# A change to a kernel

A Trainium2 kernel in raw Bass. Each change is traced through the code before it is run; then its result is given, and at the end why.

## The inputs

From the reference program:

~~~python
D_MODEL = 1024
BATCH = 1
SEQ = 512
DEPTH = 2
CHUNK = 64
D_RWKV = D_MODEL // 2
HEAD_SIZE = 64
N_HEADS = D_RWKV // HEAD_SIZE
D_DECAY_LORA = max(32, int(round(1.8 * D_MODEL ** 0.5 / 32)) * 32)
D_AAA_LORA = max(32, int(round(1.8 * D_MODEL ** 0.5 / 32)) * 32)
D_MV_LORA = max(32, int(round(0.7 * D_MODEL ** 0.5 / 32)) * 32)
D_GATE_LORA = max(32, int(round(0.6 * D_MODEL ** 0.8 / 32)) * 32)
D_POOL = D_MODEL // 2
POOL_WINDOWS = (2, 4, 8, 16)
N_POOL_GROUPS = len(POOL_WINDOWS)
POOL_GROUP = D_POOL // N_POOL_GROUPS
D_FF = ((8 * D_MODEL // 3 + 255) // 256) * 256
N_SHIFT = 3 * D_RWKV + D_DECAY_LORA + D_AAA_LORA + D_GATE_LORA
N_IN = N_SHIFT + D_POOL + 2 * D_MODEL
N_MOD = 6 * D_MODEL
EPS_RMS = 1e-6
EPS_GN = 64e-5
GRID_W = 64
PLE_DIM = 256
EPS = 1e-6
GLA_HEADS = 4
GLA_DK = 128
GLA_DV = 256
GLA_KEY = GLA_HEADS * GLA_DK
GLA_VAL = GLA_HEADS * GLA_DV
GLA_RANK = 16
GLA_TAU = 16.0
GLA_CHUNK = 64
ATTN_HEADS = 8
ATTN_KV_HEADS = 2
HEAD_DIM = 128
def setup_inputs(seed=0):
    out = dict(first_inputs(seed))
    for name, value in second_inputs(seed + 1).items():
        if name != "x":
            out[name + "_2"] = value
    return out
def setup_inputs(seed=0):
    import zlib
    import numpy as np
    out = dict(_drawn_inputs(seed))
    spreads = {}
    factors = {'mu_v': 2.956,
     'w_up': 4.793,
     'a0': 4.62,
     'v0': 5.582,
     'lnx_b': 8.0,
     'g_q_norm_2': 8.0,
     'g_k_norm_2': 8.0}
    for name, (base, spread) in spreads.items():
        noise = np.random.default_rng([zlib.crc32(name.encode()), seed]).standard_normal(out[name].shape)
        drawn = base * np.exp(spread * noise) if base else spread * noise
        out[name] = __import__('jax').numpy.asarray(drawn.astype(out[name].dtype))
    for name, factor in factors.items():
        out[name] = (out[name] * factor).astype(out[name].dtype)
    return out
~~~

## The kernel

This version passes the check below. Parts that the changes do not touch are left out, as marked.

~~~python
from contextlib import ExitStack
import numpy as np
import concourse.bass as bass
from concourse import mybir
F32 = mybir.dt.float32
F32R = mybir.dt.float32r
ALU = mybir.AluOpType
ACT = mybir.ActivationFunctionType
AX = mybir.AxisListType
P = 128
T = 512
NCH = T // P
D = 1024
DT = D // P
DEPTH = 2
SLAB = 16
D_R = 512
ZPAD = 8
RT = D_R // P
HEAD = 64
NH = D_R // HEAD
HID = 2816
HT = HID // P
HALF = HT // 2
# ... lines 25 to 30 left out
GDV = 256
# ... lines 32 to 34 left out
LEVELS = (1, 2, 4, 8, 16, 32, 64)
# ... lines 36 to 50 left out
NCOL = 2 * W1C + 8 + 2 * W2C
K_ID, K_ONES, K_HEADS, K_ROT, K_STRICT, K_INCL, K_INCLREV, K_LEVEL = 0, 1, 2, 3, 4, 5, 6, 7
# ... lines 53 to 55 left out
class Signals:
    def __init__(self, nc, ctx, known):
        self.nc, self.ctx, self.known = nc, ctx, known
        self.sems, self.count, self.at = {}, {}, {}
    def sem(self, name):
        if name not in self.sems:
            self.sems[name] = self.ctx.enter_context(self.nc.semaphore(name))
            self.count[name] = 0
        return self.sems[name]
    def passed(self, name, key=None, by=1):
        self.sem(name)
        self.count[name] += by
        if key is not None:
            self.at[(name, key)] = self.count[name]
# ... lines 70 to 76 stand in the diff
        place = [nc.sbuf_base + (-nc.sbuf_base) % 64]
        def fixed(name, shape, dt=F32):
            o = place[0]
            place[0] += (int(np.prod(shape[1:])) * 4 + 31) // 32 * 32
            return nc.alloc_sbuf_tensor_at(name, shape, dt, offset=o)
# ... lines 82 to 87 left out
        col = fixed("col", [P, NCOL])
        kst = fixed("kst", [P, NK, P])
        inv_cnt = fixed("inv_cnt", [P, 4, 16])
        sml = fixed("sml", [P, 4, 512])
# ... lines 92 to 102 stand in the diff
            o = arena + int(kb * 1024)
            assert o + int(np.prod(shape[1:])) * 4 <= nc.sbuf_usable_end, name
            return nc.alloc_sbuf_tensor_at(name, shape, dt, offset=o)
# ... lines 106 to 120 left out
        mt = [ar(f"mt{g}", 68 + 2 * g, [P, 4, P]) for g in range(2)]
        mi = [ar(f"mi{g}", 72 + 2 * g, [P, 4, P]) for g in range(2)]
        gm = [ar(f"gm{g}", 76 + 2 * g, [P, 4, P]) for g in range(2)]
# ... lines 124 to 137 left out
        yb_hi = ar("yb_hi", 16, [P, 4, T], F32R)
# ... lines 139 to 155 stand in the diff
        rope_t = ar("rope_t", 0, [P, 2, T])
# ... lines 157 to 176 left out
        gate_st2 = ar("gate_st2", 0, [P, T])
# ... lines 178 to 203 left out
        slabs = []
        slab_end = {}
        jobs = {}
# ... lines 207 to 213 stand in the diff
            kind, l, m = job
# ... lines 215 to 217 left out
        sem, count, passed = sig.sem, sig.value, sig.passed
        def done(job):
            pool, n, _, _ = jobs[job]
            return sem(f"{pool}_done"), n + 1
        def bank_of(job):
            return psum[jobs[job][2]]
        def bank_read(job):
            return sem(f"bank{jobs[job][2]}_read")
        def turn(job):
# ... lines 227 to 232 stand in the diff
            seen = set()
            def begin(name, pool):
                n = used[pool]
                first, banks = BANKS[pool]
                b, uses = first + n % banks, n // banks
                if uses:
                    pe.wait_ge(sem(f"bank{b}_read"), uses)
                else:
                    sem(f"bank{b}_read")
                used[pool] += 1
                jobs[name] = (pool, n, b, uses)
                return psum[b]
            def done_sem(name):
                return sem(f"{jobs[name][0]}_done")
            def close(name):
                closed[name] = len(closed)
                for s in touched:
                    slab_end[s] = done(name)
                touched.clear()
# ... lines 252 to 278 left out
            def group(members, ready):
                banks = [begin(name, "lin") for name, _, _, _ in members]
                for k in range(DT):
                    pe.wait_ge(sem(ready(k)[0]), count(*ready(k)))
                    seen.add(ready(k))
                    for (name, matrix, l, m), bank in zip(members, banks):
# ... lines 285 to 288 left out
                        if k == DT - 1:
                            ins.then_inc(done_sem(name), 1)
# ... lines 291 to 294 left out
            def fill(n):
                for at in range(side["at"], min(side["at"] + n, DT * len(side["jobs"]))):
# ... lines 297 to 305 left out
                    if k == DT - 1:
# ... lines 307 to 326 stand in the diff
                    pe.wait_ge(sem(ready[0]), count(*ready))
                pe.matmul(bank[:], kst[:, which, :], src, start=True, stop=True).then_inc(done_sem(name), 1)
                close(name)
# ... lines 330 to 355 left out
            def wkv_chunk(l, c):
# ... lines 357 to 385 left out
                for v in range(1, len(LEVELS)):
                    last = v == len(LEVELS) - 1
                    for g in range(2):
# ... lines 389 to 396 left out
                        ins.then_inc(done_sem(name), 1)
                        close(name)
                    for g in range(2):
# ... lines 400 to 402 left out
                        if not last:
# ... lines 404 to 418 stand in the diff
                name = ("w0", l, c)
                bank = begin(name, "aux")
# ... lines 421 to 429 left out
                ins.then_inc(done_sem(name), 1)
# ... lines 431 to 435 left out
                for g in range(2):
                    pe.wait_ge(*moved(("mamt", l, c, g, len(LEVELS) - 1)))
# ... lines 438 to 444 left out
                if c < NCH - 1:
# ... lines 446 to 452 left out
                    ins.then_inc(done_sem(name), 1)
# ... lines 454 to 463 left out
                ins.then_inc(done_sem(name), 1)
# ... lines 465 to 473 stand in the diff
                for d in range(RT):
                    for name, rows, ready in ((("zw", l, d), slice(0, 64), ("tanh_ready", l)),
# ... lines 476 to 478 left out
                        pe.matmul(bank[:], sml[rows, 0, d * P:(d + 1) * P], wa[rows, :],
                                            start=True, stop=True).then_inc(done_sem(name), 1)
                        close(name)
                    if l:
                        name = ("zv", l, d)
                        bank = begin(name, "aux")
                        pe.wait_ge(sem("ps_ready"), count("ps_ready", (l, M_GLV)))
# ... lines 486 to 503 stand in the diff
                side_jobs([(("p", l, M_POOL + d), "w_in", l, M_POOL + d) for d in range(4)]
                          + [((n, l, m), "w_in", l, m0 + m) for m in range(DT) for n, m0 in (("ga", M_GA), ("gb", M_GB))])
# ... lines 506 to 508 left out
                for d in range(RT):
# ... lines 510 to 517 left out
                    pe.matmul(bank[:], sml[0:32, 2, d * P:(d + 1) * P], gl_s[0:32, 1, :],
                                        start=False, stop=True).then_inc(done_sem(name), 1)
                    close(name)
                for d in range(4):
# ... lines 522 to 524 left out
                    pe.matmul(bank[:], sml[:, 3, d * P:(d + 1) * P], zp[:, d, 16:528],
                                        start=True, stop=True).then_inc(done_sem(name), 1)
                    close(name)
                fill(4 * DT * (2 * DT + 4))
                for m in range(DT):
                    projection(("pa", l, m), "proj_a", l, m, lambda i: ("split_ready", ("ya", l, i)),
                               kt=RT, hi=ya_hi, lo=ya_lo)
                    projection(("pb", l, m), "proj_b", l, m, lambda i: ("split_ready", ("yb", l, i)),
                               kt=4, hi=yb_hi, lo=yb_lo)
# ... lines 534 to 539 stand in the diff
                for f in range(2):
                    for m in range(HALF):
                        mm = f * HALF + m
                        if mm > 1:
# ... lines 544 to 552 stand in the diff
                                   kt=HALF, hi=hid_hi, lo=hid_lo, k0=f * HALF)
            for l in range(DEPTH):
                block1(l)
            norm_sum(("nf", 0))
            def token_major(name, l, matrix, m0):
# ... lines 558 to 560 left out
                for t in range(NCH):
# ... lines 562 to 570 left out
                    ins.then_inc(done_sem(name + (t,)), 1)
# ... lines 572 to 650 left out
            def block2(l):
# ... lines 652 to 728 left out
                for f in range(2):
                    for m in range(HALF):
                        mm = f * HALF + m
# ... lines 732 to 751 left out
        def _(act):
            af = act.activation
            def load_small(l, which):
                act.dma_start(sml[:], small[l + 2 * which]).then_inc(sem("small_in"), 16)
                passed("small_in", (("b1", "b2")[which], l), by=16)
# ... lines 757 to 763 stand in the diff
            act.wait_ge(sem("c_ready"), passed("c_ready", 0))
            load_small(0, 0)
            act.wait_ge(sem("eps_ready"), count("eps_ready", 0))
            def col1(l, name, i):
                o = l * W1C + C1[name] + i
                return col[:, o:o + 1]
# ... lines 770 to 806 left out
            def gates_before(job, stage):
                while stored[0] < len(side_order) and closed[side_order[stored[0]]] < closed[job]:
                    gate = side_order[stored[0]]
                    act.wait_ge(*done(gate))
                    if stored[0]:
                        act.wait_ge(sem("gate_out"), 16 * stored[0])
                    ins = af(stage[:], bank_of(gate)[:], ACT.Copy if gate[0] == "p" else ACT.Sigmoid)
                    ins.then_inc(bank_read(gate), 1)
                    act.wait_ge(bank_read(gate), turn(gate))
                    act.dma_start(spilled(gate), stage[:]).then_inc(sem("gate_out"), 16)
                    passed("gate_out", gate, by=16)
                    stored[0] += 1
# ... lines 819 to 829 left out
            def block1(l):
# ... lines 831 to 928 left out
                act.wait_ge(sem("split_ready"), count("split_ready", ("ya", l, RT - 1)))
                for d in range(4):
                    job = ("pool", l, d)
                    if d >= 2:
                        act.wait_ge(sem("split_ready"), count("split_ready", ("yb", l, d - 2)))
# ... lines 934 to 940 left out
                for m in range(DT):
                    if m >= 2:
                        act.wait_ge(sem("split_ready"), count("split_ready", ("mx", l, m - 2)))
# ... lines 944 to 949 stand in the diff
                for f in range(2):
                    for m in range(HALF):
                        mm = f * HALF + m
                        job = (tag + "g", l, mm)
                        if mm >= 2:
                            act.wait_ge(sem("split_ready"), count("split_ready", (hid, l, (mm - 2) // HALF, (mm - 2) % HALF)))
                        act.wait_ge(*done(job))
                        af(hs[mm % 2][:, 0, :], bank_of(job)[:], ACT.Silu).then_inc(bank_read(job), 1)
# ... lines 958 to 962 left out
            def gla_in(l, h):
# ... lines 964 to 976 left out
                if h >= 2:
                    act.wait_ge(sem("split_ready"), count("split_ready", ("go", l, 2 * (h - 2) + 1)))
                for j in range(2):
# ... lines 980 to 982 left out
                    af(sg[h % 2][:, j, :], bank_of(job)[:], ACT.Silu).then_inc(bank_read(job), 1)
                    act.wait_ge(bank_read(job), turn(job))
            def gla_decay(l, h):
                flat = lambda t: t[:].rearrange("p c t -> p (c t)")
# ... lines 987 to 995 left out
                for i in range(2):
# ... lines 997 to 1002 stand in the diff
                    af(la[i][:], ln[i][:], ACT.Exp, scale=s).then_inc(sem("scalar_step"), 1)
# ... lines 1004 to 1055 left out
                act.wait_ge(sem("split_ready"), count("split_ready", ("go", l, DT - 1)))
# ... lines 1057 to 1093 left out
                act.wait_ge(sem("split_ready"), count("split_ready", ("ao", l, DT - 1)))
# ... lines 1095 to 1105 left out
                        act.wait_ge(sem("split_ready"), count("split_ready", ("h2", l, (mm - 2) // HALF, (mm - 2) % HALF)))
# ... lines 1107 to 1134 left out
        def _(dve):
            tt, ts, stt = dve.tensor_tensor, dve.tensor_scalar, dve.scalar_tensor_tensor
# ... lines 1137 to 1142 left out
                    ins.then_inc(sem("vector_step"), 1)
                    dve.wait_ge(sem("vector_step"), passed("vector_step"))
            dve.wait_ge(sem("const_in"), 64)
            def col1(l, name, i, n=1):
                o = l * W1C + C1[name] + i
                return col[:, o:o + n]
# ... lines 1149 to 1152 left out
                dve.tensor_copy(hi, src).then_inc(sem("vector_step"), 1)
                dve.wait_ge(sem("vector_step"), passed("vector_step"))
                tt(lo, src, hi.bitcast(F32), ALU.subtract).then_inc(sem("split_ready"), 1)
                dve.wait_ge(sem("split_ready"), passed("split_ready", key))
            def square_sum(src, first, key=None):
                if first:
                    tt(ssq[:], src, src, ALU.mult).then_inc(sem("vector_step"), 1)
                    dve.wait_ge(sem("vector_step"), passed("vector_step"))
                else:
                    tt(sqt[:], src, src, ALU.mult).then_inc(sem("vector_step"), 1)
                    dve.wait_ge(sem("vector_step"), passed("vector_step"))
# ... lines 1164 to 1168 left out
                        ins.then_inc(sem("vector_step"), 1)
                        dve.wait_ge(sem("vector_step"), passed("vector_step"))
            def inv_root(job, buf):
                dve.wait_ge(*moved(job))
                dve.reciprocal(buf, buf).then_inc(sem("vector_step"), 1)
                dve.wait_ge(sem("vector_step"), passed("vector_step"))
            def spread_root(key):
                dve.wait_ge(*moved(("norm", key)))
                dve.reciprocal(root4[:], root4[:]).then_inc(sem("vector_step"), 1)
                dve.wait_ge(sem("vector_step"), passed("vector_step"))
# ... lines 1179 to 1183 left out
            def normed_inputs(key, scale_of, shift_of=None):
                job = ("rs", key)
                rs = spread_root(key)
                for i in range(DT + 1):
# ... lines 1188 to 1195 left out
                    if i:
# ... lines 1197 to 1199 left out
                        if shift_of:
                            ins = stt(in_lo[:, j, :], nts[j % 2][:], shift_of(j), hi, ALU.add, ALU.subtract)
                        else:
# ... lines 1203 to 1217 stand in the diff
                ins = stt(gsc[:, 0:8], mod[:, 8:16], 1.0, col1(l, "norm1_g", 0, 8), ALU.add, ALU.mult)
                ins.then_inc(sem("vector_step"), 1)
                dve.wait_ge(sem("vector_step"), passed("vector_step"))
                ts(omk[:, 0:4], col1(l, "k_a", 0, 4), -1.0, 1.0, ALU.mult, ALU.add).then_inc(sem("vector_step"), 1)
                dve.wait_ge(sem("vector_step"), passed("vector_step"))
                ts(omk[:, 4:8], col1(l, "lnx_g", 0, 4), -1.0, None, ALU.mult).then_inc(sem("vector_step"), 1)
                dve.wait_ge(sem("vector_step"), passed("vector_step"))
# ... lines 1225 to 1230 left out
                        ins.then_inc(sem("vector_step"), 1)
                        dve.wait_ge(sem("vector_step"), passed("vector_step"))
                normed_inputs(("n1", l), lambda i: gsc[:, i:i + 1], lambda i: mod[:, i:i + 1])
                def shift(m, n, dst):
                    dve.wait_ge(*moved(("p", l, m)))
                    z = zbuf[n % 2]
                    tt(dst, z[:, ZPAD - 1:ZPAD - 1 + T], z[:, ZPAD:ZPAD + T], ALU.subtract).then_inc(sem("vector_step"), 1)
                    dve.wait_ge(sem("vector_step"), passed("vector_step"))
                    stt(dst, dst, col1(l, "mu", m), z[:, ZPAD:ZPAD + T], ALU.mult, ALU.add).then_inc(sem("ps_ready"), 1)
                    dve.wait_ge(sem("ps_ready"), passed("ps_ready", (l, m)))
# ... lines 1241 to 1251 stand in the diff
                    ins = ts(qr[:, d, 0, :], k_f[:, d, :], col1(l, "k_k", d), None, ALU.mult)
                    ins.then_inc(sem("vector_step"), 1)
                    dve.wait_ge(sem("vector_step"), passed("vector_step"))
# ... lines 1255 to 1257 left out
                    ins.then_inc(sem("vector_step"), 1)
                    dve.wait_ge(sem("vector_step"), passed("vector_step"))
                    tt(k_f[:, d, :], k_f[:, d, :], nv[:], ALU.mult).then_inc(sem("vector_step"), 1)
                    dve.wait_ge(sem("vector_step"), passed("vector_step"))
                    for c in range(NCH):
                        cs = slice(c * P, (c + 1) * P)
                        dve.tensor_tensor_scan(lcum[:, d, cs], kst[:, K_ONES, :], sgw[:, d, cs], 0.0,
                                                  ALU.mult, ALU.add).then_inc(sem("vector_step"), 1)
                        dve.wait_ge(sem("vector_step"), passed("vector_step"))
                    lcd = lcum[:, d, :].rearrange("p (c t) -> p c t", c=NCH)
                    dve.tensor_copy(lmid[:, d, :], lcd[:, :, 63]).then_inc(sem("vector_step"), 1)
                    dve.wait_ge(sem("vector_step"), passed("vector_step"))
                    ins = tt(lcd, lcd, lmid[:, d, :].unsqueeze(2).to_broadcast([P, NCH, P]), ALU.subtract)
                    ins.then_inc(sem("vector_step"), 1)
                    dve.wait_ge(sem("vector_step"), passed("vector_step"))
# ... lines 1273 to 1279 stand in the diff
                dve.wait_ge(sem("vector_step"), passed("vector_step"))
                dve.memset(sscal[:, :, NCH - 1:NCH], 0.0).then_inc(sem("lcum_ready"), 1)
                dve.wait_ge(sem("lcum_ready"), passed("lcum_ready", l))
                for d in range(RT):
                    inv = tmp[:, d, :]
                    dve.wait_ge(*moved(("kk", l, d)))
                    ts(inv, inv, 1e-12, None, ALU.max).then_inc(sem("vector_step"), 1)
                    dve.wait_ge(sem("vector_step"), passed("vector_step"))
                    dve.reciprocal(inv, inv).then_inc(sem("vector_step"), 1)
                    dve.wait_ge(sem("vector_step"), passed("vector_step"))
                    tt(qr[:, d, 0, :], qr[:, d, 0, :], inv, ALU.mult).then_inc(sem("vector_step"), 1)
                    dve.wait_ge(sem("vector_step"), passed("vector_step"))
                    tt(b_f[:, d, :], b_f[:, d, :], qr[:, d, 0, :], ALU.mult).then_inc(sem("vector_step"), 1)
                    dve.wait_ge(sem("vector_step"), passed("vector_step"))
                    dve.wait_ge(sem("decay_ready"), count("decay_ready", (l, d)))
                    tt(qr[:, d, 0, :], qr[:, d, 0, :], sgw[:, d, :], ALU.mult).then_inc(sem("vector_step"), 1)
                    dve.wait_ge(sem("vector_step"), passed("vector_step"))
                    r = qr[:, d, 1, :]
                    shift(M_R + d, 7 + d, r)
                    stt(tmp[:, d, :], r, col1(l, "r_k", d), k_f[:, d, :], ALU.mult, ALU.mult).then_inc(sem("rk_ready"), 1)
# ... lines 1300 to 1306 stand in the diff
                    tt(k_f[:, d, :], k_f[:, d, :], lcum[:, d, :], ALU.mult).then_inc(sem("vector_step"), 1)
                    dve.wait_ge(sem("vector_step"), passed("vector_step"))
                    if l:
                        shift(M_V + d, 11 + d, nv[:])
                        tt(v_f[:, d, :], v_f[:, d, :], nv[:], ALU.subtract).then_inc(sem("vector_step"), 1)
                        dve.wait_ge(sem("vector_step"), passed("vector_step"))
                        tt(v_f[:, d, :], v_f[:, d, :], gate_v[:, d, :], ALU.mult).then_inc(sem("vector_step"), 1)
                        dve.wait_ge(sem("vector_step"), passed("vector_step"))
                        tt(v_f[:, d, :], v_f[:, d, :], nv[:], ALU.add).then_inc(sem("vector_step"), 1)
# ... lines 1316 to 1321 stand in the diff
                    job = ("rk", l, d)
# ... lines 1323 to 1328 left out
                for d in range(RT):
# ... lines 1330 to 1332 left out
                    stt(y, bank_of(job)[:], 1.0 / HEAD, y, ALU.mult, ALU.subtract).then_inc(bank_read(job), 1)
# ... lines 1334 to 1337 left out
                    tt(y, y, yr[d % 2][:], ALU.mult).then_inc(sem("vector_step"), 1)
                    dve.wait_ge(sem("vector_step"), passed("vector_step"))
                    ins = ts(y, y, omk[:, 4 + d:5 + d], col1(l, "lnx_b", d), ALU.mult, ALU.add)
                    ins.then_inc(sem("vector_step"), 1)
                    dve.wait_ge(sem("vector_step"), passed("vector_step"))
                    tt(y, y, bonus[:, d, :], ALU.add).then_inc(sem("vector_step"), 1)
                    dve.wait_ge(sem("vector_step"), passed("vector_step"))
# ... lines 1345 to 1352 left out
                for m in range(DT):
# ... lines 1354 to 1359 left out
                    tt(mt_[0][:], mt_[0][:], mt_[1][:], ALU.add).then_inc(sem("vector_step"), 1)
                    dve.wait_ge(sem("vector_step"), passed("vector_step"))
# ... lines 1362 to 1369 left out
                ins = stt(gsc[:, 8:16], mod[:, 32:40], 1.0, col1(l, "norm2_g", 0, 8), ALU.add, ALU.mult)
                ins.then_inc(sem("vector_step"), 1)
                dve.wait_ge(sem("vector_step"), passed("vector_step"))
# ... lines 1373 to 1378 stand in the diff
                        dve.wait_ge(*moved(("fg", l, mm)))
                        job = ("fu", l, mm)
                        h = hs[mm % 2]
                        dve.wait_ge(*done(job))
                        tt(h[:, 1, :], h[:, 0, :], bank_of(job)[:], ALU.mult).then_inc(bank_read(job), 1)
# ... lines 1384 to 1391 stand in the diff
                        ins = stt(x[:, m, :], bank_of(job)[:], gate2[:, m:m + 1], x[:, m, :], ALU.mult, ALU.add)
# ... lines 1393 to 1397 left out
            def wkv_chunk(l, c):
                pair = kst[:, K_STRICT:K_INCL + 1, :]
# ... lines 1400 to 1410 left out
                            ins.then_inc(sem("vector_step"), 1)
                            dve.wait_ge(sem("vector_step"), passed("vector_step"))
                for g in range(2):
                    ins = tt(mt[g][:], units[:, 4 * g:4 * g + 4, 0, :], four(K_LEVEL), ALU.mult)
                    ins.then_inc(sem("vector_step"), 1)
                    dve.wait_ge(sem("vector_step"), passed("vector_step"))
                    tt(mt[g][:], four(K_ID), mt[g][:], ALU.subtract).then_inc(sem("mt_ready"), 1)
                    dve.wait_ge(sem("mt_ready"), passed("mt_ready", (l, c, g)))
                for v in range(1, len(LEVELS)):
# ... lines 1420 to 1423 left out
                    for g in range(2):
                        flat = lambda t: t[:].rearrange("p j t -> p (j t)")
                        if v < len(LEVELS) - 1:
                            job = ("mam", l, c, g, v)
# ... lines 1428 to 1439 stand in the diff
                    dve.wait_ge(*done(job))
# ... lines 1441 to 1451 left out
                            ins.then_inc(sem("vector_step"), 1)
                            dve.wait_ge(sem("vector_step"), passed("vector_step"))
# ... lines 1454 to 1458 left out
            def pool_windows(l):
                dve.wait_ge(*done(("y", l, NCH - 1)))
                dve.memset(zp[:, :, 0:16], 0.0).then_inc(sem("vector_step"), 1)
                dve.wait_ge(sem("vector_step"), passed("vector_step"))
                for i in range(2):
                    dve.memset(zs[i][:, 0:16], 0.0).then_inc(sem("vector_step"), 1)
                    dve.wait_ge(sem("vector_step"), passed("vector_step"))
                for d, win in enumerate(WINDOWS):
                    dve.wait_ge(sem("zp_in"), count("zp_in", (l, 3)))
                    src, span, n = zp[:, d, :], 1, 0
                    while span < win:
# ... lines 1470 to 1473 left out
                        src, span, n = dst, 2 * span, n + 1
# ... lines 1475 to 1540 left out
            def gla_core(l, h):
# ... lines 1542 to 1570 left out
                for n in range(NCH - 1):
# ... lines 1572 to 1574 left out
                    for i in range(2):
                        part = bank[:, i * GDV:(i + 1) * GDV]
                        c = n if i == 0 else NCH - 2 - n
                        src = part
                        if n:
# ... lines 1580 to 1586 left out
                            src = gs[i][:, n, :]
# ... lines 1588 to 1646 left out
            def block2(l):
# ... lines 1648 to 1708 left out
                for f in range(2):
                    for m in range(HALF):
                        mm = f * HALF + m
# ... lines 1712 to 1739 left out
        def _(pool):
            for s in range(len(slabs)):
# ... lines 1742 to 1747 left out
                pool.tensor_tensor(w_lo[j][:], raw[j][:], w_hi[j][:].bitcast(F32), ALU.subtract).then_inc(
# ... lines 1749 to 1772 stand in the diff
            for i in range(DT):
                sp.wait_ge(sem("x_done"), count("x_done", i))
                sp.dma_start(out[:, i, :], x[:, i, :]).then_inc(sem("out_stored"), 16)
            sp.wait_ge(sem("out_stored"), 16 * DT)
        return {**sig.at}, slabs
def constants():
# ... lines 1779 to 1796 left out
    rope = np.ascontiguousarray(np.stack([np.cos(full), np.sin(full)], 1).astype(f))
# ... lines 1798 to 1800 left out
def columns(vectors):
    parts = []
    for v in vectors:
        v = np.asarray(v).reshape(-1)
        parts.append(np.pad(v, (0, -v.size % P)).reshape(-1, P).T)
    return np.concatenate(parts, 1)
def kernel(**inputs):
# ... lines 1808 to 1810 left out
    mats, rope, cnt = constants()
    feature_major = lambda t: np.ascontiguousarray(t.T.reshape(-1, P, t.shape[0]).transpose(1, 0, 2))
    z = lambda *s: np.zeros(s, np.float32)
    cols, small = [], []
# ... lines 1815 to 1837 left out
    for l in range(DEPTH):
# ... lines 1839 to 1845 left out
        small.append(np.concatenate([up[:, None], feature_major(a["p_2"][l, 0]), z(P, 1, 512)], 1))
# ... lines 1847 to 1853 stand in the diff
        counts, slabs = emit(nc, known, *args)
        return nc, counts, slabs
    _, counts, slabs = build(None, 400)
    nc, _, slabs = build(counts, len(slabs))
    stream = np.zeros((len(slabs), P, SLAB, P), np.float32)
# ... lines 1859 to 1866 stand in the diff
    r = run_bass_kernel_spmd(nc, [arrays], core_ids=[0])
    got = r.results[0]["out"]
    return np.ascontiguousarray(got.transpose(2, 1, 0).reshape(1, T, D))
~~~

## The check

Each version is built for the chip and then run in the instruction-level simulator with its race detector on. The run must end, and the outputs must be finite and agree with the reference within bounds. A version can fail by a data race, a semaphore race, a deadlock, NaN or inf, wrong values, a read of memory that it has not written, or a refusal by the build. The simulator fills memory that was never written with NaN and refuses most reads of bytes that still belong to an earlier tile.

## Change 1, to the kernel above

~~~diff
--- before.py
+++ after.py
@@ -70,7 +70,7 @@
         return self.count[name]
     def value(self, name, key):
         return self.known[(name, key)] if self.known else 1
-def emit(nc, known, wstream, ada_slabs, xT, cT, cols, consts, rope, inv_count, small, out):
+def emit(nc, known, wstream, ada_slabs, xT, c_rows, cols, consts, rope, inv_count, small, out):
     with ExitStack() as ctx:
         sig = Signals(nc, ctx, known)
         psum = [ctx.enter_context(nc.psum_tensor(f"psum{i}", [P, 512], F32)) for i in range(8)]
@@ -92,11 +92,9 @@
         mod = fixed("mod", [P, 48])
         gsc = fixed("gsc", [P, 16])
         omk = fixed("omk", [P, 8])
-        c_act = fixed("c_act", [P, 8])
         gate2 = fixed("gate2", [P, 8])
         root4 = fixed("root4", [P, NCH])
         eps = fixed("eps", [P, 4])
-        ada_of = lambda mm: (2 * mm,) if mm < HT - 1 else (2 * mm, 2 * mm + 2, 2 * mm + 4)
         order1 = [M_WA, M_GL, M_GLV] + [m + d for m in (M_K, M_R, M_V) for d in range(RT)]
         arena = place[0]
         def ar(name, kb, shape, dt=F32):
@@ -139,17 +137,19 @@
         yb_lo = ar("yb_lo", 24, [P, 4, T], F32R)
         mx_lo = ar("mx_lo", 0, [P, DT, T], F32R)
         mx_hi = ar("mx_hi", 68, [P, DT, T], F32R)
-        ssq = ar("ssq", 86, [P, T])
-        sqt = ar("sqt", 88, [P, T])
-        diag = ar("diag", 90, [P, NCH, P])
-        nt = ar("nt", 92, [P, T])
+        ssq = ar("ssq", 86.25, [P, T])
+        sqt = ar("sqt", 88.25, [P, T])
+        diag = ar("diag", 90.25, [P, NCH, P])
+        nt = ar("nt", 92.25, [P, T])
         sq_ = [ssq, sqt]
         nts = [nt, sqt]
         gin = [[ar(f"gin{i}{j}", 40 + 4 * i + 2 * j, [P, T]) for j in range(2)] for i in range(2)]
         mt_ = [ar(f"mt_{i}", 48 + 2 * i, [P, T]) for i in range(2)]
-        ada_first = [ar(f"ada_first{i}", 8 * i, [P, SLAB, P]) for i in range(8)]
-        ada_0 = [ar(f"ada_0{i}", kb, [P, SLAB, P]) for i, kb in enumerate((32, 40, 82.25))]
-        ada_1 = [ar(f"ada_1{i}", kb, [P, SLAB, P]) for i, kb in enumerate((24, 72))]
+        c_act = ar("c_act", 82.25, [P, D])
+        ada_buf = {kb: ar(f"ada_at{kb}", kb, [P, 2, D]) for kb in (0, 8, 16, 24, 32, 40, 48, 56, 72)}
+        ada_order = ([(0, m, 8 * m) for m in range(8)] + [(0, 8 + m, 32 if m in (0, 2, 4, 6, 8, 10, 12) else 40)
+                                                              for m in range(16)]
+                     + [(1, m, (24, 72)[m % 2]) for m in range(24)])
         hid_hi = ar("hid_hi", 0, [P, HALF, T], F32R)
         hid_lo = ar("hid_lo", 40, [P, HALF, T], F32R)
         hs = [ar(f"hs{i}", 64 + 4 * i, [P, 2, T]) for i in range(2)]
@@ -207,7 +207,7 @@
         used = {"lin": 0, "bg": 0, "aux": 0}
         BANKS = {"lin": (0, 3), "bg": (3, 1), "aux": (4, 4)}
         closed = {}
-        ada_at = []
+        ada_issue = {}
         cursor = {"slab": None, "at": SLAB}
         spill = nc.dram_tensor("spill", (36 * DEPTH, P, T), F32).ap()
         def spilled(job):
@@ -227,6 +227,8 @@
             return jobs[job][3] + 1
         def moved(job):
             return bank_read(job), turn(job)
+        def half(t, b, second):
+            return t.rearrange("p (n s b) -> p n s b", s=2, b=b)[:, :, second, :]
         block = ctx.enter_context(nc.Block())
         @block.tensor
         def _(pe):
@@ -307,20 +309,6 @@
                         ins.then_inc(done_sem(name), 1)
                         close(name)
                     side["at"] = at + 1
-            def ada(l, m0, slots):
-                name = ("ada", l, m0)
-                n = len(ada_at)
-                buf = slots[(m0 // 2) % len(slots)]
-                ada_at.append((buf, l, m0, len(slabs)))
-                bank = begin(name, "lin")
-                pe.wait_ge(sem(f"ada_in{n % 8}"), 16 * (n // 8 + 1))
-                pe.wait_ge(sem("c_ready"), count("c_ready", 0))
-                for j in range(2):
-                    for k in range(DT):
-                        ins = pe.matmul(bank[:, j:j + 1], buf[:, DT * j + k, :], c_act[:, k:k + 1],
-                                        start=(k == 0), stop=(k == DT - 1))
-                ins.then_inc(done_sem(name), 1)
-                close(name)
             def ones_sum(name, src, which, ready=None):
                 bank = begin(name, "aux")
                 if ready:
@@ -404,15 +392,15 @@
                             name = ("mam", l, c, g, v)
                             bank = begin(name, "aux")
                             for j in range(4):
-                                ins = pe.matmul(bank[:, j * P:(j + 1) * P], mt[g][:, j, :], gm[g][:, j, :],
-                                                start=True, stop=True)
+                                ins = pe.matmul(half(bank[:, j * P:(j + 1) * P], LEVELS[v], 0), mt[g][:, j, :],
+                                                half(gm[g][:, j, :], LEVELS[v], 0), start=True, stop=True)
                             ins.then_inc(done_sem(name), 1)
                             close(name)
                         name = ("mamt", l, c, g, v)
                         bank = begin(name, "aux")
                         for j in range(4):
-                            ins = pe.matmul(bank[:, j * P:(j + 1) * P], gm[g][:, j, :], mt[g][:, j, :],
-                                            start=True, stop=True)
+                            ins = pe.matmul(half(bank[:, j * P:(j + 1) * P], LEVELS[v], 1), gm[g][:, j, :],
+                                            half(mt[g][:, j, :], LEVELS[v], 1), start=True, stop=True)
                         ins.then_inc(done_sem(name), 1)
                         close(name)
                 fill(1)
@@ -465,9 +453,6 @@
                 close(name)
             def block1(l):
                 h_in = lambda i: ("split_ready", ("n1", l, i))
-                if l == 0:
-                    for m in range(0, 16, 2):
-                        ada(0, m, ada_first)
                 norm_sum(("n1", l))
                 group([(("p", l, m), "w_in", l, m) for m in (M_WA, M_GL, M_GLV)], h_in)
                 pe.wait_ge(sem("small_in"), count("small_in", ("b1", l)))
@@ -486,18 +471,11 @@
                         pe.matmul(bank[:], sml[32:64, 2, d * P:(d + 1) * P], gl_s[32:64, 1, :],
                                             start=True, stop=True).then_inc(done_sem(name), 1)
                         close(name)
-                late = list(range(16, 48, 2)) if l == 0 else []
-                def modulation():
-                    for m in late[:2]:
-                        ada(0, m, ada_0)
-                    del late[:2]
                 for m in range(M_K, M_K + RT):
                     projection(("p", l, m), "w_in", l, m, h_in)
-                    modulation()
                 for d in range(RT):
                     ones_sum(("kk", l, d), tmp[:, d, :], K_HEADS, ("kksq_ready", (l, d)))
                     projection(("p", l, M_R + d), "w_in", l, M_R + d, h_in)
-                    modulation()
                 for d in range(RT):
                     projection(("p", l, M_V + d), "w_in", l, M_V + d, h_in)
                     ones_sum(("rk", l, d), tmp[:, d, :], K_HEADS, ("rk_ready", (l, d)))
@@ -534,6 +512,8 @@
                 for m in range(DT):
                     projection(("wo", l, m), "w_out", l, m, lambda i: ("split_ready", ("mx", l, i)),
                                hi=mx_hi, lo=mx_lo)
+                if l == 0:
+                    ada_issue[1] = len(slabs)
                 norm_sum(("n2", l))
                 h_in = lambda i: ("split_ready", ("n2", l, i))
                 group([(("fg", l, 0), "w_gu", l, 0), (("fu", l, 0), "w_gu", l, HT), (("fg", l, 1), "w_gu", l, 1)], h_in)
@@ -544,9 +524,6 @@
                             projection(("fg", l, mm), "w_gu", l, mm, h_in)
                         if mm:
                             projection(("fu", l, mm), "w_gu", l, HT + mm, h_in)
-                        if l == 0:
-                            for a in ada_of(mm):
-                                ada(1, a, ada_1)
                     for m in range(DT):
                         projection(("fd", l, f, m), "w_down", l, m,
                                    lambda i: ("split_ready", ("hid", l, f, i)),
@@ -757,7 +734,7 @@
             act.dma_start(col[:], cols).then_inc(sem("const_in"), 16)
             act.dma_start(kst[:], consts).then_inc(sem("const_in"), 16)
             act.dma_start(inv_cnt[:], inv_count).then_inc(sem("const_in"), 16)
-            act.dma_start(c_act[:], cT).then_inc(sem("const_in"), 16)
+            act.dma_start(c_act[:], c_rows).then_inc(sem("const_in"), 16)
             act.dma_start(x[:], xT).then_inc(sem("x_in"), 16)
             act.wait_ge(sem("const_in"), 64)
             af(c_act[:], c_act[:], ACT.Silu).then_inc(sem("c_ready"), 1)
@@ -944,6 +921,12 @@
                     gate_back(gin[m % 2][0][:], ("ga", l, m))
                     gate_back(gin[m % 2][1][:], ("gb", l, m))
                 norm_root(("n2", l))
+                if l == 0:
+                    act.wait_ge(*done(("wo", l, DT - 1)))
+                    act.dma_start(c_act[:], c_rows).then_inc(sem("c_in"), 16)
+                    act.wait_ge(sem("c_in"), 16)
+                    af(c_act[:], c_act[:], ACT.Silu).then_inc(sem("c_ready"), 1)
+                    act.wait_ge(sem("c_ready"), passed("c_ready", 1))
                 high_parts(("n2", l), lambda i: mod[:, 24 + i:25 + i])
                 ffn(l, "f", "hid")
             def ffn(l, tag, hid):
@@ -997,6 +980,7 @@
                     af(ln[i][:], ln[i][:], ACT.Ln, bias=eps[:, 2:3]).then_inc(sem("log_ready"), 1)
                     act.wait_ge(sem("log_ready"), passed("log_ready", (l, h, i)))
             def gla_core(l, h):
+                gates_before(("gkt", l, h, 0), gate_st2)
                 for i in range(2):
                     s = (1.0, -1.0)[i] / TAU
                     act.wait_ge(sem("cum_ready"), count("cum_ready", (l, h, i)))
@@ -1203,15 +1187,26 @@
                             ins = tt(in_lo[:, j, :], nts[j % 2][:], hi, ALU.subtract)
                         ins.then_inc(sem("split_ready"), 1)
                         dve.wait_ge(sem("split_ready"), passed("split_ready", key + (j,)))
-            def ada(l, m):
-                job = ("ada", l, m)
-                dve.wait_ge(*done(job))
-                tt(mod[:, m:m + 2], bank_of(job)[:, 0:2], col1(l, "ada_b", m, 2), ALU.add).then_inc(bank_read(job), 1)
-                dve.wait_ge(bank_read(job), turn(job))
+            ada_done = [0]
+            def ada(pairs):
+                for n in range(ada_done[0], ada_done[0] + pairs):
+                    l, pair, kb = ada_order[n]
+                    buf = ada_buf[kb]
+                    dve.wait_ge(sem(f"ada_in{n % 8}"), 16 * (n // 8 + 1))
+                    for j in range(2):
+                        m = 2 * pair + j
+                        ins = stt(buf[:, j, :], buf[:, j, :], 1.0, c_act[:], ALU.mult, ALU.mult,
+                                  accum_out=mod[:, m:m + 1])
+                        ins.then_inc(sem("ada_step"), 1)
+                        dve.wait_ge(sem("ada_step"), passed("ada_step", (n, j)))
+                    m = 2 * pair
+                    tt(mod[:, m:m + 2], mod[:, m:m + 2], col1(l, "ada_b", m, 2), ALU.add).then_inc(sem("vector_step"), 1)
+                    dve.wait_ge(sem("vector_step"), passed("vector_step"))
+                ada_done[0] += pairs
             def block1(l):
                 if l == 0:
-                    for m in range(0, 16, 2):
-                        ada(0, m)
+                    dve.wait_ge(sem("c_ready"), count("c_ready", 0))
+                    ada(8)
                     dve.wait_ge(sem("x_in"), 16)
                     for i in range(DT):
                         square_sum(x[:, i, :], i == 0, ("n1", 0) if i == DT - 1 else None)
@@ -1241,11 +1236,6 @@
                 shift(M_WA, 0, wa[:])
                 shift(M_GL, 1, gl_s[:, 0, :])
                 shift(M_GLV, 2, gl_s[:, 1, :])
-                late = list(range(16, 48, 2)) if l == 0 else []
-                def modulation():
-                    for m in late[:2]:
-                        ada(0, m)
-                    del late[:2]
                 for d in range(RT):
                     shift(M_K + d, 3 + d, k_f[:, d, :])
                     dve.wait_ge(*moved(("za", l, d)))
@@ -1273,7 +1263,8 @@
                     ins = tt(sgw[:, d, :], lcum[:, d, :], sgw[:, d, :], ALU.subtract)
                     ins.then_inc(sem("vector_step"), 1)
                     dve.wait_ge(sem("vector_step"), passed("vector_step"))
-                    modulation()
+                    if l == 0:
+                        ada(1 if d else 2)
                 lc = lcum[:].rearrange("p d (c t) -> p d c t", c=NCH)
                 ins = tt(sscal[:, :, 0:NCH - 1], lc[:, :, 0:NCH - 1, P - 1], lmid[:, :, 1:NCH], ALU.add)
                 ins.then_inc(sem("vector_step"), 1)
@@ -1300,7 +1291,8 @@
                     dve.wait_ge(sem("rk_ready"), passed("rk_ready", (l, d)))
                     tt(r, r, e_neg[d % 2][:], ALU.mult).then_inc(sem("r_ready"), 1)
                     dve.wait_ge(sem("r_ready"), passed("r_ready", (l, d)))
-                    modulation()
+                    if l == 0:
+                        ada(2)
                 for d in range(RT):
                     tt(b_f[:, d, :], b_f[:, d, :], lcum[:, d, :], ALU.mult).then_inc(sem("vector_step"), 1)
                     dve.wait_ge(sem("vector_step"), passed("vector_step"))
@@ -1316,6 +1308,8 @@
                         dve.wait_ge(sem("vector_step"), passed("vector_step"))
                     else:
                         shift(M_V + d, 11 + d, v_f[:, d, :])
+                        if d < RT - 1:
+                            ada(1)
                 dve.memset(st[:], 0.0).then_inc(sem("wkv_in"), 1)
                 dve.wait_ge(sem("wkv_in"), passed("wkv_in", l))
                 for d in range(RT):
@@ -1373,6 +1367,8 @@
                 normed_inputs(("n2", l), lambda i: gsc[:, 8 + i:9 + i], lambda i: mod[:, 24 + i:25 + i])
                 dve.tensor_copy(gate2[:], mod[:, 40:48]).then_inc(sem("vector_step"), 1)
                 dve.wait_ge(sem("vector_step"), passed("vector_step"))
+                if l == 0:
+                    dve.wait_ge(sem("c_ready"), count("c_ready", 1))
                 for f in range(2):
                     for m in range(HALF):
                         mm = f * HALF + m
@@ -1384,8 +1380,7 @@
                         dve.wait_ge(bank_read(job), turn(job))
                         split(h[:, 1, :], hid_hi[:, m, :], hid_lo[:, m, :], ("hid", l, f, m))
                         if l == 0:
-                            for a in ada_of(mm):
-                                ada(1, a)
+                            ada(1 if mm < HT - 2 else 2)
                     for m in range(DT):
                         job = ("fd", l, f, m)
                         dve.wait_ge(*done(job))
@@ -1428,12 +1423,15 @@
                             dve.wait_ge(*done(job))
                             bank = bank_of(job)
                             dve.wait_ge(*moved(("inv_t", l, c, g)))
-                            tt(flat(mi[g]), flat(mi[g]), bank[:], ALU.subtract).then_inc(bank_read(job), 1)
+                            part = half(flat(mi[g]), LEVELS[v], 0)
+                            ins = tt(part, part, half(bank[:], LEVELS[v], 0), ALU.subtract)
+                            ins.then_inc(bank_read(job), 1)
                             dve.wait_ge(bank_read(job), turn(job))
                         job = ("mamt", l, c, g, v)
                         dve.wait_ge(*done(job))
                         bank = bank_of(job)
-                        tt(flat(mt[g]), flat(mt[g]), bank[:], ALU.subtract).then_inc(bank_read(job), 1)
+                        part = half(flat(mt[g]), LEVELS[v], 1)
+                        tt(part, part, half(bank[:], LEVELS[v], 1), ALU.subtract).then_inc(bank_read(job), 1)
                         dve.wait_ge(bank_read(job), turn(job))
                 if c < NCH - 1:
                     job = ("state", l, c)
@@ -1749,24 +1747,21 @@
                     sem("slab_split"), 1)
         @block.sync
         def _(sp):
-            def load_ada(e):
-                buf, l, m0, _ = ada_at[e]
-                src = ada_slabs[l, m0 // 2]
-                sp.dma_start(buf[:], src).then_inc(sem(f"ada_in{e % 8}"), 16)
-            for e in range(8):
-                load_ada(e)
-            e = 8
+            def load_ada(n):
+                l, pair, kb = ada_order[n]
+                before = [i for i in range(n) if ada_order[i][2] == kb]
+                if before:
+                    sp.wait_ge(sem("ada_step"), count("ada_step", (before[-1], 1)))
+                if l == 1 and n < 26:
+                    sp.wait_ge(*done(("wo", 0, DT - 1)))
+                sp.dma_start(ada_buf[kb][:], ada_slabs[l, pair]).then_inc(sem(f"ada_in{n % 8}"), 16)
+            ada_before = [0] * 10 + [3, 3, 4, 4, 5, 5, 5, 6, 6, 6, 6, 7, 7, 8]
+            ada_before += [ada_issue[1] + 2 + n + (6 if n >= 12 else 0) for n in range(24)]
+            n = 0
             for s in range(len(slabs)):
-                while e < len(ada_at) and ada_at[e][3] + 2 <= s:
-                    if e == 8:
-                        sp.wait_ge(sem("split_ready"), count("split_ready", ("n1", 0, DT - 1)))
-                    elif e in (24, 25):
-                        sp.wait_ge(*done(("wo", 0, DT - 1)))
-                    else:
-                        _, l, m0, _ = ada_at[e - (5 if e < 11 else 3 if e < 24 else 2)]
-                        sp.wait_ge(*done(("ada", l, m0)))
-                    load_ada(e)
-                    e += 1
+                while n < len(ada_order) and ada_before[n] <= s:
+                    load_ada(n)
+                    n += 1
                 if s >= 2:
                     sp.wait_ge(sem("slab_split"), s - 1)
                 sp.dma_start(raw[s % 2][:], wstream[s]).then_inc(sem(f"slab_in{s % 2}"), 16)
@@ -1847,7 +1842,7 @@
     weights["w_in"], weights["w_in2"] = np.stack(w_in), np.stack(w_in2)
     def build(known, n_slabs):
         nc = bacc.Bacc("TRN2", target_bir_lowering=False, num_devices=1)
-        shapes = {"weight_slabs": (n_slabs, P, SLAB, P), "ada_slabs": (DEPTH, 24, P, SLAB, P), "x_in": (P, DT, T), "c_in": (P, DT), "cols": (P, NCOL),
+        shapes = {"weight_slabs": (n_slabs, P, SLAB, P), "ada_slabs": (DEPTH, 24, P, 2, D), "x_in": (P, DT, T), "c_in": (P, D), "cols": (P, NCOL),
                   "consts": (P, NK, P), "rope": (P, 2, T), "inv_count": (P, 4, 16), "small": (4, P, 4, 512)}
         args = [nc.dram_tensor(n, s, F32, kind="ExternalInput").ap() for n, s in shapes.items()]
         args.append(nc.dram_tensor("out", (P, DT, T), F32, kind="ExternalOutput").ap())
@@ -1859,8 +1854,8 @@
     for s, blocks in enumerate(slabs):
         for i, (name, l, k, m) in enumerate(blocks):
             stream[s, :, i] = weights[name][l, k * P:(k + 1) * P, m * P:(m + 1) * P]
-    ada = a["ada_w"].reshape(DEPTH, DT, P, 24, 2, P).transpose(0, 3, 2, 4, 1, 5).reshape(DEPTH, 24, P, SLAB, P)
-    arrays = {"weight_slabs": stream, "ada_slabs": ada, "x_in": feature_major(a["x"][0]), "c_in": columns([a["c"]]),
+    ada = a["ada_w"].reshape(DEPTH, D, 24, 2, P).transpose(0, 2, 4, 3, 1)
+    arrays = {"weight_slabs": stream, "ada_slabs": ada, "x_in": feature_major(a["x"][0]), "c_in": np.broadcast_to(a["c"], (P, D)),
               "cols": np.concatenate(cols, 1), "consts": mats, "rope": rope, "inv_count": cnt,
               "small": np.stack(small)}
     arrays = {k: np.ascontiguousarray(v, dtype=np.float32) for k, v in arrays.items()}
~~~

### Trace

1. The hunks, in order.
- `emit` takes `c_rows`; fixed `c_act` (32 bytes) and `ada_of` go.
- `ssq`, `sqt`, `diag`, `nt` move up 0.25 KiB. `c_act` becomes arena [P, 1024] at 82.25; `ada_buf` holds nine [P, 2, 1024] buffers; `ada_order` lists 48 loads.
- `ada_issue` and `half` are added.
- PE loses `ada`; `mam` and `mamt` write half the columns.
- PE `block1` loses its ada calls and records `ada_issue[1]`.
- ACT loads `c_rows`, reloads `c_act` after `wo`, and calls `gates_before(("gkt", l, h, 0), gate_st2)`.
- DVE `ada` is a multiply with `accum_out`, spread over the K, R, V and FFN loops; the `mt`/`mi` subtractions take halves.
- SP loads by `ada_before`, ordered by `ada_step`.
- Host shapes and layouts of `ada_slabs` and `c_in` change.

2. Layout. `ada_w` becomes (l, D, 24, 2, P), then transpose (0, 2, 4, 3, 1) gives (l, pair, p, j, k). So `buf[p, j, k]` is W[k, 256·pair + 128·j + p], and its product with `c_act` summed over k is column m = 2·pair + j of `mod`. `np.broadcast_to(a["c"], (P, D))` gives every partition the whole c. Both match [P, 2, D] and [P, D].

3. The new instruction is `stt(buf, buf, 1.0, c_act, mult, mult, accum_out=mod[:, m:m+1])`. Both SBUF inputs start in quadrant 0, so the Trainium skill's hang rule for inputs in different quadrants is not met. All is fp32; the in-place output coincides with its input exactly. Does the accumulator add, or fold with mult? The Trainium skill speaks of a fused accumulator but does not state this builder's fold for this form. A remaining doubt, not a fault shown by a line. The bias add follows after waits on `ada_step`, so the same-engine read is guarded.

4. Trips of DVE: 8 at the start; K loop 2+1+1+1 = 5; R loop 2·4 = 8; V loop 3. That is 24 = layer 0. In the FFN, mm 0..19 take one each, 20 and 21 two: 24. Total 48 = `len(ada_order)`; `ada_before` has 10+14+24 = 48.

5. Buffer reuse. Loads 0–7 use 0..56 KiB. n=8 (32) waits `ada_step` of (4,1) = 10; n=9 (40) waits (5,1) = 12. Later loads wait on the latest prior user. m=14 goes to 40 and waits n=21; m=15 waits n=22. n=24 (24 KiB) and n=25 (72 KiB) also wait for `wo`, which read `mx_hi` at 68–84. Closed.

6. Semaphores `ada_in{n % 8}`: could load n+8 complete before DVE's wait on load n? n=8 is issued after pair 4 finished, past the wait on n=0; n=16 waits (14,1), past n=8; n=32 waits (30,1), past n=24. Each increment is ordered after the earlier wait. `ada_step` counts up on DVE only.

7. Deadlock in layer 0: does SP ever hold back a slab that DVE needs to free the load? At s=0, loads 8 and 9 need only pairs 4 and 5, whose data and `c_ready` need no slab. At s=3, n=10 and 11 need pairs 8 and 9 (K d=0): 24+8 = 32 blocks, slabs 0–1, issued. s=4, n=13 needs pair 11 (K d=2): 48 blocks, slabs 0–2. s=5, n=15 and 16 need pairs 13 and 14 (R d=0): 64 blocks, slabs 0–3, and loads 13, 14 precede. s=6, n=20 needs pair 18 (R d=2): 80 blocks, slabs 0–4, and load 18 precedes. s=7, n=22 needs pair 21 (V d=0): 96 blocks, slabs 0–5. s=8, n=23 needs pair 22 (V d=1): 104 blocks, slabs to 6. All are issued by then.

8. Layer 1, with L = `ada_issue[1]`. Pair k≥2 loads at s = L+2+k (+6 from 12). k=2 waits for mm=0: 24 blocks, at most slab L+1, and L+3 is issued. k=13 waits for mm=11: 16·12+88 = 280 blocks, at most slab L+17, with SP at L+21. Conversely, DVE stalled at mm=21 waits for k=23 at s=L+31, which needs slab L+28 split. `split` of `hid` stands before `ada`, so PE runs on into `fd` and fills three lin banks: 440+33 = 473 blocks, reaching about L+28. Progress continues.

9. `c_act` at 82.25–86.25 overlaps `mx_hi` (to 84). First life: last read is pair 23 in V d=2, before DVE itself writes `mx_hi`. Second life: ACT waits `done(("wo", 0, DT - 1))`, reloads, waits `c_in` 16, applies Silu, raises `c_ready` to 2; DVE waits that before its FFN loop. `ssq` starts at 86.25, exactly past it. Does `nt`, now ending at 94.25, or the longer stay at 40 and 82.25 meet an unseen tensor? The neighbours at 94 and the V-stage tensors are left out; the old 82.25 buffer already reached 90.25 through the R loop. Nothing printed collides.

10. `mod` hazards. `gate2` copies 40:48 before layer 1 overwrites it. Pair 12 overwrites 24:26 at mm=12, after the `n2` consumers of those columns, as `fg` depends on them. ACT's readers lie behind DVE-fed norm sums.

11. Halves of the triangular inverse. `mt` begins as identity minus masked `units`, and `mt.T` multiplies `gm` to update `mi`. With units laid out [s, t], s before t, `mt` is upper and `mi` lower. A level of half-size b then adds to `mi` only columns in the first half of each 2b block, to `mt` only the second. The diff uses 0 and 1 accordingly. `LEVELS[1]` = 2 after level 1 went into the initial `mt`; `LEVELS[6]` = 64 gives one pair per 128 columns. DVE reads exactly the columns PE wrote: in 512 columns, n = 256/b groups align with each 128-column matrix. No unwritten PSUM is read, and `start=True` on each group suits the bank because none accumulates. The unseen construction of `gm` is the one reservation.

12. The added `gates_before` in `gla_core`: it stores side gates closed before `gkt`, waiting for `gate_out` before reusing `gate_st2`. `gate_st2` and `rope_t` both start at 0; the `rope_t` load and the PE order around `gkt` are left out. Nothing printed makes PE wait for this ACT step before those gates.

13. Forecast. The riskiest new access is the reloaded `c_act` over `mx_hi`, closed by the `wo` wait and `c_ready` 2. Remaining risks are the accumulator's fold (wrong values), unseen arena neighbours (a race) and the gate order near `gkt` (a deadlock). None follows from a printed line, so a pass is forecast.

Verdict before the run: it passes the check (chance of passing: 75 in 100).

### Result

The version passed the check.

## Why change 1 passed

A near version read memory that it had not written, or went out of bounds:

~~~text
RuntimeError: Attempt to read data for sbuf tensor c_act_127 (id: 84) accessed memory that's potentially conflicting with
  - ssq_117 (line 103, 
~~~

From that version to this one:

~~~diff
--- before.py
+++ after.py
@@ -138,8 +138,8 @@
         mx_lo = ar("mx_lo", 0, [P, DT, T], F32R)
         mx_hi = ar("mx_hi", 68, [P, DT, T], F32R)
-        ssq = ar("ssq", 86, [P, T])
-        sqt = ar("sqt", 88, [P, T])
-        diag = ar("diag", 90, [P, NCH, P])
-        nt = ar("nt", 92, [P, T])
+        ssq = ar("ssq", 86.25, [P, T])
+        sqt = ar("sqt", 88.25, [P, T])
+        diag = ar("diag", 90.25, [P, NCH, P])
+        nt = ar("nt", 92.25, [P, T])
         sq_ = [ssq, sqt]
         nts = [nt, sqt]
@@ -148,5 +148,6 @@
         c_act = ar("c_act", 82.25, [P, D])
         ada_buf = {kb: ar(f"ada_at{kb}", kb, [P, 2, D]) for kb in (0, 8, 16, 24, 32, 40, 48, 56, 72)}
-        ada_order = ([(0, m, 8 * m) for m in range(8)] + [(0, 8 + m, (32, 40)[m % 2]) for m in range(16)]
+        ada_order = ([(0, m, 8 * m) for m in range(8)] + [(0, 8 + m, 32 if m in (0, 2, 4, 6, 8, 10, 12) else 40)
+                                                              for m in range(16)]
                      + [(1, m, (24, 72)[m % 2]) for m in range(24)])
         hid_hi = ar("hid_hi", 0, [P, HALF, T], F32R)
@@ -1264,5 +1265,5 @@
                     dve.wait_ge(sem("vector_step"), passed("vector_step"))
                     if l == 0:
-                        ada(1)
+                        ada(1 if d else 2)
                 lc = lcum[:].rearrange("p d (c t) -> p d c t", c=NCH)
                 ins = tt(sscal[:, :, 0:NCH - 1], lc[:, :, 0:NCH - 1, P - 1], lmid[:, :, 1:NCH], ALU.add)
@@ -1292,5 +1293,5 @@
                     dve.wait_ge(sem("r_ready"), passed("r_ready", (l, d)))
                     if l == 0:
-                        ada(3)
+                        ada(2)
                 for d in range(RT):
                     tt(b_f[:, d, :], b_f[:, d, :], lcum[:, d, :], ALU.mult).then_inc(sem("vector_step"), 1)
@@ -1308,4 +1309,6 @@
                     else:
                         shift(M_V + d, 11 + d, v_f[:, d, :])
+                        if d < RT - 1:
+                            ada(1)
                 dve.memset(st[:], 0.0).then_inc(sem("wkv_in"), 1)
                 dve.wait_ge(sem("wkv_in"), passed("wkv_in", l))
@@ -1753,5 +1756,6 @@
                     sp.wait_ge(*done(("wo", 0, DT - 1)))
                 sp.dma_start(ada_buf[kb][:], ada_slabs[l, pair]).then_inc(sem(f"ada_in{n % 8}"), 16)
-            ada_before = [0] * 8 + [2 + n // 4 for n in range(16)] + [ada_issue[1] + 2 + n for n in range(24)]
+            ada_before = [0] * 10 + [3, 3, 4, 4, 5, 5, 5, 6, 6, 6, 6, 7, 7, 8]
+            ada_before += [ada_issue[1] + 2 + n + (6 if n >= 12 else 0) for n in range(24)]
             n = 0
             for s in range(len(slabs)):
~~~

The tightest place is the enlarged `c_act`: `ar("c_act", 82.25, [P, D])` takes 4 KiB per partition, 82.25 to 86.25 KiB. With `ssq` at 86 the two share 256 bytes per partition. The near version's message names exactly this pair: a read of `c_act` conflicting with `ssq`. In block 1 the DVE runs `ada(8)` first, then `square_sum` writes `ssq`, and later `ada` calls in the K loop read `c_act` again, so its tail would by then hold squares. The line `ssq = ar("ssq", 86.25, [P, T])` starts at the byte where `c_act` ends; `sqt`, `diag` and `nt` follow at 2 KiB steps, up to 94.25.

The other printed overlap, with `mx_hi` (68 to 84 KiB), is handled in time: ACT waits `done(("wo", 0, DT - 1))`, reloads `c_rows`, applies Silu, and the DVE waits `count("c_ready", 1)` before the FFN's `ada`.

The rule comes from the message (the simulator refuses most reads of a tensor's bytes once another has written them, until they are written again through that tensor) and the offsets from the code. The near version also differs in the `ada` schedule and `ada_before`; its message says nothing of those.

The trace in hindsight. The forecast was right. Step 9 decided it: "`ssq` starts at 86.25, exactly past it", recounted as 82.25 + 4 = 86.25. Step 4's totals hold: 8+5+8+3 = 24 and 20+2·2 = 24; 10+14+24 = 48 entries in `ada_before`. Step 5's waits also recount: (4,1) is the tenth increment, (5,1) the twelfth. 

In step 8 only the last slab figure, "about L+28", is approximate; 24 and 280 blocks do end at most in slabs L+1 and L+17. Step 12 passes over `begin`, where PE waits for `bank{b}_read` before it reuses a bank, a count that `gates_before` raises through `ins.then_inc(bank_read(gate), 1)`. Step 3's accumulator fold, step 9's unseen neighbours, step 11's `gm` and step 12's gate order rested on left-out lines or a guess; the simulator pass settles them for this build, not for the chip.

To carry over. When a buffer at a hand-set offset grows, compute its new end in bytes and compare it with the start of every neighbour written while it is still to be read; order any remaining overlap by a wait and a reload.
